# A change to a kernel

A Trainium2 kernel in Tile. Each change is traced through the code before it is run; then its result is given, and at the end why.

## The inputs

From the reference program:

~~~python
D_MODEL = 4096
BATCH = 1
SEQ = 256
DEPTH = 1
CHUNK = 64
LEFT_CHUNKS = 8
BAND = LEFT_CHUNKS + 1
ATT_WIDTH = D_MODEL // 2
CONV_WIDTH = D_MODEL - ATT_WIDTH
N_HEADS = 16
HEAD_DIM = ATT_WIDTH // N_HEADS
MAX_REL = 256
CONV_K = 31
PLE_DIM = 256
EPS = 1e-6
NEG_INF = -1e30
IN_COLS = 4 * ATT_WIDTH + 3 * CONV_WIDTH
kernel_name = "hymba_chunked_attn_conformer_conv_block"
_drawn_inputs = setup_inputs
def setup_inputs(seed: int = 0) -> dict:
    key = jax.random.key(seed)
    ks = jax.random.split(key, 20)
    n = jax.random.normal
    f = jnp.float32
    return {
        "x": n(ks[0], (BATCH, SEQ, D_MODEL), f),
        "p": n(ks[1], (DEPTH, BATCH, SEQ, PLE_DIM), f),
        "norm_in_g": 1.0 + 0.05 * n(ks[2], (DEPTH, D_MODEL), f),
        "w_in": n(ks[3], (DEPTH, D_MODEL, IN_COLS), f) * D_MODEL ** -0.5,
        "rel_table": 0.1 * n(ks[4], (DEPTH, N_HEADS, 2 * MAX_REL + 1), f),
        "w_dw": n(ks[5], (DEPTH, CONV_K, CONV_WIDTH), f) * CONV_K ** -0.5,
        "b_dw": 0.02 * n(ks[6], (DEPTH, CONV_WIDTH), f),
        "conv_ln_g": 1.0 + 0.05 * n(ks[7], (DEPTH, CONV_WIDTH), f),
        "conv_ln_b": 0.02 * n(ks[8], (DEPTH, CONV_WIDTH), f),
        "w_pw": n(ks[9], (DEPTH, CONV_WIDTH, CONV_WIDTH), f) * CONV_WIDTH ** -0.5,
        "b_pw": 0.02 * n(ks[10], (DEPTH, CONV_WIDTH), f),
        "attn_out_g": 1.0 + 0.05 * n(ks[11], (DEPTH, ATT_WIDTH), f),
        "conv_out_g": 1.0 + 0.05 * n(ks[12], (DEPTH, CONV_WIDTH), f),
        "w_out": n(ks[13], (DEPTH, D_MODEL, D_MODEL), f) * D_MODEL ** -0.5,
        "ple_norm_g": 1.0 + 0.05 * n(ks[14], (DEPTH, D_MODEL), f),
        "w_ple_gate": n(ks[15], (DEPTH, D_MODEL, D_MODEL), f) * D_MODEL ** -0.5,
        "b_ple_gate": 0.02 * n(ks[16], (DEPTH, D_MODEL), f),
        "w_ple": n(ks[17], (DEPTH, PLE_DIM, D_MODEL), f) * PLE_DIM ** -0.5,
        "final_g": 1.0 + 0.05 * n(ks[18], (D_MODEL,), f),
    }
def setup_inputs(seed=0):
    import zlib
    import numpy as np
    out = dict(_drawn_inputs(seed))
    spreads = {}
    factors = {'b_dw': 3.814,
     'conv_ln_g': 2.827,
     'conv_ln_b': 8.0,
     'b_pw': 5.087,
     'attn_out_g': 3.434,
     'conv_out_g': 3.451,
     'ple_norm_g': 27.21,
     'b_ple_gate': 64.0}
    for name, (base, spread) in spreads.items():
        noise = np.random.default_rng([zlib.crc32(name.encode()), seed]).standard_normal(out[name].shape)
        drawn = base * np.exp(spread * noise) if base else spread * noise
        out[name] = __import__('jax').numpy.asarray(drawn.astype(out[name].dtype))
    for name, factor in factors.items():
        out[name] = (out[name] * factor).astype(out[name].dtype)
    return out
~~~

## The kernel

This version passes the check below. Parts that the changes do not touch are left out, as marked.

~~~python
from collections import deque
from contextlib import ExitStack, contextmanager
from functools import partial
import concourse.bass as bass
import concourse.tile as tile
from concourse import mybir
from concourse.masks import make_identity
from concourse._compat import with_exitstack
F32 = mybir.dt.float32
F32R = mybir.dt.float32r
AF = mybir.ActivationFunctionType
ALU = mybir.AluOpType
AX = mybir.AxisListType
P = 128
NB = 512
KC = 2
WARM = (5, 3, 2)
EPS = 1e-6
NEG = -1e30
@with_exitstack
def hybrid_block(
    ctx: ExitStack,
# ... lines 23 to 43 left out
):
    nc = tc.nc
    _, T, D = x.shape
    NH = T // P
    AW = attn_out_g.shape[1]
    CW = conv_out_g.shape[1]
    H = rel_table.shape[1]
    HD = AW // H
    TAPS = w_dw.shape[1]
    PAD = TAPS - 1
    PLE = p.shape[3]
    KD = D // P
    KCW = CW // P
    GH = NB // HD
    MAXR = (rel_table.shape[2] - 1) // 2
    assert HD == P and NH == 2
    sides = [tc.nc.default_side, bass.opposite_side(tc.nc.default_side)]
    def pool(name, bufs, stack=ctx, side=0, **kw):
        return stack.enter_context(tc.tile_pool(name=name, bufs=bufs, side=sides[side], **kw))
    cpool = pool("cpool", 1)
    act = pool("act", 8)
    wpool = pool("wpool", 5)
    big = pool("big", 8)
    keep = pool("keep", 1)
    ps_acc = pool("ps_acc", 4, space=bass.MemoryType.PSUM)
    ps_tmp = pool("ps_tmp", 4, space=bass.MemoryType.PSUM)
    first_scratch, first_sums = ExitStack(), ExitStack()
    spool = pool("spool", 2, first_scratch, 1)
    upool = pool("upool", 2, first_sums)
    more = None
    def tmp_psum():
        return ps_tmp.tile([P, 512], F32, tag="tmp", name="tmp_ps")
    pin = tc.keep_in_program_order
    gin_rows = spool.tile([KD, P], F32, tag="s", name="gin_rows")
    nc.sync.dma_start(gin_rows, norm_in_g[0].rearrange("(k q) -> k q", q=P))
    o_q, o_k, o_v, o_za = 0, AW, 2 * AW, 3 * AW
    o_a, o_g, o_zc = 4 * AW, 4 * AW + CW, 4 * AW + 2 * CW
    w_in0 = w_in[0]
    x_first = act.tile([P, NH, NB], F32, tag="act", name="xin")
    def two_columns(w, kb, col, apart):
        rows = w[kb * P : (kb + 1) * P, :]
        return bass.AP(
            tensor=rows.tensor, offset=rows.offset + col,
            ap=[list(rows.ap[0]), [apart, 2], [1, NB]],
        )
    w_first = [wpool.tile([P, 2, NB], F32, tag="w", name="wt") for _ in range(2)]
    for j, col in enumerate((o_a, o_g)):
        nc.scalar.dma_start(w_first[0][:, j], w_in0[:P, col : col + NB])
    for lo, hi in ((0, P), (P, 2 * P), (2 * P, NB)):
        nc.sync.dma_start(
            x_first[:, :, lo:hi], x[0, :, lo:hi].rearrange("(h q) n -> q h n", q=P)
        )
    pin(nc.sync.dma_start(w_first[1], two_columns(w_in0, 1, o_a, o_g - o_a)))
    idle = spool.tile([P, NB], mybir.dt.bfloat16, tag="pT", name="idle")
    nc.vector.memset(idle, 0.0)
    idle_out = cpool.tile([P, 1], F32, name="idle_out")
    pin(nc.scalar.activation(idle_out, idle[:, :1], AF.Sigmoid))
    idle_ps = tmp_psum()
    def warm(n):
        for _ in range(n):
            pin(nc.tensor.matmul(idle_ps, idle[:, :P], idle, start=True, stop=True))
    warm(WARM[0])
    ident = cpool.tile([P, P], F32, name="ident")
    make_identity(nc, ident)
    mean_w = spool.tile([P, P], F32, name="mean_w", bufs=1)
    nc.gpsimd.memset(mean_w, 1.0 / CW)
    mhalf = cpool.tile([P, NH], F32, name="mhalf")
    nc.gpsimd.memset(mhalf, -0.5)
    def rsqrt(dst, src, n):
        nc.vector.tensor_scalar(dst, src, 1.0 / n, EPS, ALU.mult, ALU.add)
        nc.gpsimd.tensor_tensor(dst, dst, mhalf[:, : dst.shape[1]], ALU.pow)
    gin_ps = tmp_psum()
    pin(nc.tensor.transpose(gin_ps[:, :KD], gin_rows, ident[:KD, :KD]))
    warm(WARM[1])
    g_in = cpool.tile([P, KD], F32, name="g_in")
    pin(nc.vector.tensor_copy(g_in, gin_ps[:, :KD]))
    def big_tile(pool=None):
        return (pool or big).tile([P, 4, 2, T], F32R, tag="big", name="big_t")
    def split_from_psum(dst, i, src, scale):
        hi, lo = dst[:, i, 0, :], dst[:, i, 1, :]
        return (
            nc.scalar.activation(hi, src, AF.Identity, scale=scale),
            nc.vector.scalar_tensor_tensor(
                lo, src, scale, hi.bitcast(F32), ALU.mult, ALU.subtract
            ),
        )
    last_transpose = []
    def transposed(src, blocks, then=lambda ins: None):
        pt = tmp_psum()
        for i, b in enumerate(blocks):
            for h in range(NH):
                last_transpose[:] = [
                    nc.tensor.transpose(
                        pt[:, i * T + h * P : i * T + (h + 1) * P],
                        src[:, h, b * P : (b + 1) * P],
                        ident,
                    )
                ]
                then(*last_transpose)
        return [pt[:, i * T : (i + 1) * T] for i in range(len(blocks))]
    later = deque()
    def fill(n):
        with queued_behind(recent[1:]):
            for _ in range(min(n, len(later))):
                later.popleft()()
    def weight_parts(w, col, k0, kc, tiles=None):
        wt = wpool.tile([P, KC, NB], F32, tag="w", name="wt")
        nc.sync.dma_start(
            wt[:, :kc, :],
            w[k0 * P : (k0 + kc) * P, col : col + NB].rearrange("(k q) n -> q k n", q=P),
        )
        return parts_of(wt, kc, tiles)[0]
    def part_tiles():
        return [wpool.tile([P, KC, NB], F32R, tag=tag, name=tag, bufs=3) for tag in ("wh", "wl")]
    def parts_of(wt, kc, tiles=None):
        if tiles is None:
            tiles = part_tiles()
        wh, wl = tiles
        made = (
            nc.scalar.copy(wh[:, :kc, :], wt[:, :kc, :]),
            nc.vector.tensor_tensor(
                wl[:, :kc, :], wt[:, :kc, :], wh[:, :kc, :].bitcast(F32), ALU.subtract
            ),
        )
        recent[:] = made
        return (wh, wl), made
    recent = []
    @contextmanager
    def queued_behind(made):
        with ExitStack() as queued:
            for ins in made:
                queued.enter_context(tc.issue_after(ins.ins))
            yield
    def accumulate(acc, h, lhs, kb, wh, wl, k, kblocks, then=lambda ins: None):
        t, i = lhs[kb // 4], kb % 4
        xh = t[:, i, 0, h * P : (h + 1) * P]
        xl = t[:, i, 1, h * P : (h + 1) * P]
        for kind in range(3):
            a, b = ((xh, wh), (xl, wh), (xh, wl))[kind]
            then(
                nc.tensor.matmul(
                    acc, a, b[:, k, :],
                    start=kb == 0 and kind == 0, stop=kb == kblocks - 1 and kind == 2,
                )
            )
    def product(w, col, lhs, kblocks, pool=None, tag="acc", fills=2):
        acc = [
            (pool or ps_acc).tile([P, NB], F32, tag=tag, name=f"acc{h}") for h in range(NH)
        ]
        for k0 in range(0, kblocks, KC):
            kc = min(KC, kblocks - k0)
            wh, wl = weight_parts(w, col, k0, kc)
            for k in range(kc):
                for h in range(NH):
                    accumulate(acc[h], h, lhs, k0 + k, wh, wl, k, kblocks)
            fill(fills)
        return acc
    def sum_rows():
        return [spool.tile([P, NB], F32, tag="row", name="comb", bufs=3) for _ in range(2)]
    def combined_parts(dst, at, s, a, a01, a11, g, then=lambda ins: None):
        a00, a10 = a[:, :P], a[:, P:]
        s3, s5, s2, s4 = (s[:, i * P : (i + 1) * P] for i in range(4))
# ... lines 206 to 210 left out
        def split():
            hi, lo = dst[:, at : at + 2, 0, :], dst[:, at : at + 2, 1, :]
            src = s.rearrange("q (i t) -> q i t", t=T)
            then(nc.scalar.copy(hi, src))
            then(nc.vector.tensor_tensor(lo, src, hi.bitcast(F32), ALU.subtract))
        return split
    def combine(dst, at, pts, g):
        a, s = sum_rows()
        nc.scalar.activation(a[:, :T], pts[0], AF.Identity, scale=g[:, :1])
        combined_parts(dst, at, s, a[:, :T], pts[1][:, :P], pts[1][:, P:], g[:, 1:2])()
    def combine_again(dst, at, t, i, rows, then=lambda ins: None):
        a, s = rows
        then(
            nc.vector.tensor_tensor(
                a.rearrange("q (i t) -> q i t", t=T), t[:, i : i + 2, 0, :].bitcast(F32),
                t[:, i : i + 2, 1, :].bitcast(F32), ALU.add,
            )
        )
        return combined_parts(dst, at, s, a[:, :T], a[:, T : T + P], a[:, T + P :], 1.0, then)
    def comb_tile(combs, n_kept=0):
        if len(combs) < D // NB // 2 - 1 + n_kept:
            combs.append(big_tile(more))
        else:
            combs.append(keep.tile([P, 4, 2, T], F32R, tag="comb", name="comb_t"))
    def operand(src, g, c, tiles, combs, pool=None, combined=True):
        t = big_tile(pool)
        if c % 2 == 0:
            comb_tile(combs)
        for pair in range(2):
            blocks = (2 * pair, 2 * pair + 1)
            pts = transposed(src, blocks)
            for b, pt in zip(blocks, pts):
                split_from_psum(t, b, pt, g[:, b : b + 1])
            if pair == 0 and combined:
                combine(combs[c // 2], 2 * (c % 2), pts, g[:, :2])
        tiles.append(t)
    def pair_parts(src):
        tiles = [upool.tile([P, 2, NB], F32R, tag=tag, name=tag) for tag in ("uh", "ul")]
        return parts_of(src, 2, tiles)[0]
    def units(text):
        return [(int(u.rstrip("*+")), u[-1] if u[-1] in "*+" else "") for u in text.split()]
    dense = units("1 0* 3 2* 5 4* 6* 7 8* 9 10* 11 12* 14* 13 15")
    first = units("0 1 3 5 7 9 11 13 15 2* 8 4* 10 6* 12 14")
    early = units("1 3 5 0+ 7 9 2+ 11 13 4+ 15 8 6+ 10 12 14")
    early_six = units("1 3 5 7 0* 9 2* 11 4* 13 6* 15 8* 10* 12 14")
    early_fills = (5, 6, 1, 5, 6, 1, 5, 6, 1, 5, 6, 1, 2, 5, 5, 4)
# ... lines 257 to 260 left out
        w, col, lhs, comb, order, on_helpers, ahead=None, fills=(0,), on_begin=None, apart=NB,
        left=(), begin=None,
    ):
        c = [[ps_acc.tile([P, NB], F32, tag="acc", name=f"acc{h}{j}") for j in range(2)] for h in range(NH)]
# ... lines 265 to 267 left out
        for n, (_, seven) in enumerate(order[: len(order) - n_left]):
# ... lines 269 to 271 left out
        made, held = [], []
# ... lines 273 to 286 left out
        def add(name, x, w2, n, final, kinds=range(3), then=lambda ins: None):
            for kind in kinds:
                a, b = ((x[0], w2[0]), (x[1], w2[0]), (x[0], w2[1]))[kind]
                made.append(
                    nc.tensor.matmul(
                        banks[name], a, b, start=name not in begun,
                        stop=final and ends[name] == n and kind == 2 and not (left and name in "P2 P3 P4"),
                    )
                )
                begun.add(name)
                then(made[-1])
        def block(kb, h):
            t = lhs[kb // 4]
            return [t[:, kb % 4, q, h * P : (h + 1) * P] for q in range(2)]
        def add_plain(n, k, wh, wl, **kw):
            pair = order[n][0]
            for j in range(2):
                for h in range(NH):
                    name = (("P2", "P3"), ("P4", "X"))[h][j]
                    add(name, block(2 * pair + k, h), (wh[:, j], wl[:, j]), n, k == 1, **kw)
        sums = {}
        def sums_ahead(n):
            for m in range(n, min(n + 3, len(order))):
                if order[m][1] != "+" or m in sums:
                    continue
                ua = sums[m] = upool.tile([P, 2, NB], F32, tag="u", name="ua")
                rows = w[2 * order[m][0] * P : (2 * order[m][0] + 1) * P, :]
                step = P * rows.ap[0][0]
                def columns(first, step):
                    return bass.AP(
                        tensor=rows.tensor, offset=rows.offset + first,
                        ap=[list(rows.ap[0]), [step, 2], [1, NB]],
                    )
                nc.sync.dma_start(ua, columns(col + apart, 0))
                nc.gpsimd.dma_start(ua, columns(col, step + apart), accum_op=ALU.add)
        done, after = 0, ExitStack()
        if begin:
            done, behind = begin(add_plain)
            for ins in behind:
                after.enter_context(tc.issue_after(ins.ins))
        last_seven = max((n for n, (_, seven) in enumerate(order) if seven), default=None)
        for n, (pair, seven) in enumerate(order):
            if n < done:
# ... lines 330 to 333 left out
            for k in range(2):
                wt = wpool.tile([P, 2, NB], F32, tag="w", name="wt")
                if seven == "+" and k == 0:
                    nc.sync.dma_start(wt[:, 0], w[2 * pair * P : (2 * pair + 1) * P, col : col + NB])
                else:
                    nc.sync.dma_start(wt, two_columns(w, 2 * pair + k, col, apart))
                wts.append(wt)
            sums_ahead(n)
            if n >= len(order) - n_left:
                for k in range(2):
                    tiles = left[2 * (n - len(order) + n_left) + k]
                    held.append((2 * pair + k, parts_of(wts[k], 2, tiles and tiles())[0]))
                fill(fills[n % len(fills)])
                continue
            if not seven:
                for k in range(2):
                    add_plain(n, k, *parts_of(wts[k], 2)[0])
                fill(fills[n % len(fills)])
                continue
            begins = not helper
            if begins:
                for name in ("P1", "P5", "P7", "P6"):
                    helper[name] = ps_tmp.tile([P, NB], F32, tag="tmp", name=f"acc_{name}")
# ... lines 357 to 363 left out
            else:
                ua = upool.tile([P, 2, NB], F32, tag="u", name="ua")
# ... lines 366 to 370 left out
            if seven != "+":
                ub = upool.tile([P, 2, NB], F32, tag="u", name="ub")
# ... lines 373 to 375 left out
            recent[:] = latest
            first = len(made)
            def s_of(i):
                t, at = comb[pair] if isinstance(comb, dict) else (comb[pair // 4], pair % 4)
                return [t[:, at + i // 2, q, (i % 2) * P : (i % 2 + 1) * P] for q in range(2)]
            k0, k1 = 2 * pair, 2 * pair + 1
# ... lines 382 to 390 left out
            if begins:
                tc.add_manual_dep(
                    made[first].ins, last_transpose[0].ins.name,
                    mybir.DependencyInfo(mybir.DependencyClass.NoSync, mybir.DependencyReason.DATA),
                    reason="transposes before the helpers take their banks",
                )
            if n == last_seven:
                on_helpers(helper)
            fill(fills[n % len(fills)])
        after.close()
        return (c, add_left) if left else c
    tt, stt = nc.vector.tensor_tensor, nc.vector.scalar_tensor_tensor
    QUARTERS = ((0, 0), (1, 0), (0, 1), (1, 1))
    def helper_sums(helper, z):
        nc.scalar.copy(z[1][0], helper["P1"])
        tt(z[1][0], helper["P6"], z[1][0], ALU.add)
        tt(z[0][1], helper["P5"], z[1][0], ALU.add)
        tt(z[1][0], helper["P7"], z[1][0], ALU.add)
        tt(z[1][1], helper["P5"], z[1][0], ALU.add)
    def sum_tiles():
        t = [spool.tile([P, NH, NB], F32, tag="stage", name="z") for _ in range(2)]
        return t, [[t[j][:, h] for j in range(2)] for h in range(NH)]
    def scaled_pair(w, col, apart, order, r, fills, **kw):
        t, z = [], []
        def on_helpers(helper):
            for dst, src in zip((t, z), sum_tiles()):
                dst.extend(src)
            nc.scalar.activation(z[0][0], helper["P1"], AF.Identity, scale=r[:, :1])
            helper_sums(helper, z)
            for h, j in QUARTERS[1:]:
                nc.scalar.activation(z[h][j], z[h][j], AF.Identity, scale=r[:, h : h + 1])
        c = mixed_product(w, col, xT, xS, order, on_helpers, fills=fills, apart=apart, **kw)
        for h, j in QUARTERS:
            stt(
                z[h][j], c[h][j], r[:, h : h + 1], z[h][j],
                ALU.mult, ALU.subtract if j else ALU.add,
            )
        return t
    def square_sum(dst, src, scale=1.0):
        junk = spool.tile([P, NB], mybir.dt.bfloat16, tag="junk", name="junk", bufs=1)
        return nc.scalar.activation(junk[:, : src.shape[1]], src, AF.Square, scale=scale, accum_out=dst)
    def rstd_of(partial, n, name):
        r = cpool.tile([P, partial.shape[1]], F32, name=name)
        nc.vector.tensor_reduce(r, partial, AX.X, ALU.add)
        rsqrt(r, r, n)
        return r
    ssq_x = cpool.tile([P, NH, D // NB], F32, name="ssq_x")
    xT = []
    xS = {}
    for c in range(0, 4, 2):
        if c:
            t = upool.tile([P, 4, 2, T], F32R, tag="big", name="big_t", bufs=1)
        else:
            t = keep.tile([P, 4, 2, T], F32R, tag="comb", name="comb_t")
        xS.update({2 * c: (t, 0), 2 * c + 2: (t, 2)})
    r_x = cpool.tile([P, NH], F32, name="r_x")
    def combinations(c, then=lambda ins: None):
        rest = []
        def begin():
            rows = spool.tile([P, 2, NB], F32, tag="stage", name="comb")
            rest.append(
                combine_again(*xS[2 * c], xT[c], 0, (rows[:, 0], rows[:, 1]), then)
            )
        return begin, lambda: rest.pop()()
    def first_pairs(add):
        xin, weights, made = [x_first], [w_first], {}
        n_x = D // NB
        def load(n):
            weights.append([])
            for k in range(2):
                t = wpool.tile([P, 2, NB], F32, tag="w", name="wt")
                pin(nc.sync.dma_start(t, two_columns(w_in0, 2 * first[n][0] + k, o_a, o_g - o_a)))
                weights[n].append(t)
            if n < n_x:
                t = act.tile([P, NH, NB], F32, tag="act", name="xin")
                src = x[0, :, n * NB : (n + 1) * NB].rearrange("(h q) n -> q h n", q=P)
                pin(nc.sync.dma_start(t, src))
                xin.append(t)
        def parts(n, k):
            made[n, k], both = parts_of(weights[n][k], 2)
            for ins in both:
                pin(ins)
        def high(k, cols=slice(0, 2)):
            pin(nc.vector.tensor_copy(made[0, k][0][:, cols], w_first[k][:, cols]))
        def low(k):
            wh, wl = made[0, k]
            pin(nc.vector.tensor_tensor(wl, w_first[k], wh.bitcast(F32), ALU.subtract))
        def operands(c, *banks):
            pts = [zip(blocks, transposed(xin[c], blocks, then=pin)) for blocks in banks]
            for b, pt in (one for turn in zip(*pts) for one in turn):
                both = split_from_psum(xT[c], b, pt, g_in[:, 4 * c + b : 4 * c + b + 1])
                last[:] = [*(pin(i) for i in both), *last_transpose]
        def products(n, k, *kinds):
            for kind in kinds or (range(3),):
                add(n, k, *made[n, k], kinds=kind, then=pin)
        last = []
        sums = deque(part for c in range(1, 4) for part in combinations(c, pin))
        xT.append(big_tile())
        load(1)
        for k in range(2):
# ... lines 491 to 506 left out
        for n in range(1, n_x + 1):
# ... lines 508 to 511 left out
            for h in range(NH):
                pin(square_sum(ssq_x[:, h, n - 1 : n], xin[n - 1][:, h, :]))
            if n >= 3:
                for dst, src in parameter_loads[2 * (n - 3) : 2 * (n - 2)]:
                    pin(nc.scalar.dma_start(dst, src))
            if n == n_x:
                parameters(pin)
# ... lines 519 to 521 left out
            if n < n_x:
                xT.append(big_tile())
                operands(n, (0, 1), (2, 3))
                parts(n + 1, 1)
            if n == n_x - 1:
                behind[:] = last
            products(n, 1, *split)
        nc.vector.tensor_reduce(r_x, ssq_x, AX.X, ALU.add)
        rsqrt(r_x, r_x, D)
        later.extend(combinations(0))
        return n_x + 1, behind
    rows = [(conv_ln_g, KCW), (conv_ln_b, KCW), (b_dw, KCW), (attn_out_g, AW // P),
            (conv_out_g, KCW), (ple_norm_g, KD)]
    n_rows = sum(n for _, n in rows)
    at = [sum(n for _, n in rows[:i]) for i in range(len(rows))]
    prm_rows = spool.tile([n_rows, P], F32, tag="s", name="prm_rows")
    DWC = 4
    DWR = TAPS * KCW // DWC
    dw_rows = spool.tile([DWR, DWC, P], F32, tag="hd", name="dw_rows", bufs=5)
    taps = w_dw[0].rearrange("t (b j q) -> (t b) j q", j=DWC, q=P)
    parameter_loads = [
        (prm_rows[r0 : r0 + n, :], src[0].rearrange("(k q) -> k q", q=P))
        for (src, n), r0 in zip(rows, at)
    ] + [
        (dw_rows[lo:hi], taps[lo:hi])
        for lo, hi in ((0, DWR // 32 * 32), (DWR // 32 * 32, DWR))
    ]
    prm = cpool.tile([P, n_rows], F32, name="prm")
    ln_g, ln_b, bdw, ga, gc, gp = (prm[:, a : a + n] for a, (_, n) in zip(at, rows))
    dw = spool.tile([P, KCW, TAPS], F32, name="dw", bufs=1)
    def parameters(then):
# ... lines 553 to 570 left out
    def conv_tap(cv, uT, i, b, k):
        if k == PAD:
            nc.vector.tensor_scalar(
                cv[:, i, :], uT[:, i, :], dw[:, b, k : k + 1], bdw[:, b : b + 1], ALU.mult, ALU.add
            )
        else:
            nc.vector.scalar_tensor_tensor(
                cv[:, i, PAD - k :], uT[:, i, : T + k - PAD], dw[:, b, k : k + 1],
                cv[:, i, PAD - k :], ALU.mult, ALU.add,
            )
    def more_combinations(pair):
        if pair in (7, 9):
            c = (pair + 1) // 2
            xS[2 * c] = act.tile([P, 2, 2, T], F32R, tag="act", name="comb_x"), 0
            later.extendleft(reversed(combinations(c)))
    def glu_conv(c):
        if c == 0:
            sg, gate = scaled_pair(
                w_in0, o_a, o_g - o_a, first, r_x, (1,), begin=first_pairs
            )
        else:
            last = c == CW // NB - 1
            sg, gate = scaled_pair(
                w_in0, o_a + c * NB, o_g - o_a, *((early_six, r_x, six_fills) if last else (early, r_x, early_fills)),
                ahead=more_combinations if last else None,
            )
        for h in range(NH):
            nc.scalar.activation(gate[:, h, :], gate[:, h, :], AF.Sigmoid)
            tt(sg[:, h, :], sg[:, h, :], gate[:, h, :], ALU.mult)
        uT = spool.tile([P, 4, T], F32, tag="hd", name="uT", bufs=5)
        for pair in range(2):
            pt = tmp_psum()
            for i in range(2):
                for h in range(NH):
                    b = 2 * pair + i
                    nc.tensor.transpose(
                        pt[:, i * T + h * P : i * T + (h + 1) * P],
                        sg[:, h, b * P : (b + 1) * P],
                        ident,
                    )
            nc.scalar.copy(
                uT[:, 2 * pair : 2 * pair + 2, :], pt.rearrange("q (i t) -> q i t", t=T)
            )
        cv = act.tile([P, 4, T], F32, tag="act", name="cv")
        for i in range(4):
            for k in reversed(range(TAPS)):
                later.append(partial(conv_tap, cv, uT, i, 4 * c + i, k))
        conv.append(cv)
    uS = []
    def layer_norm_swish():
        add = nc.vector.tensor_tensor
        st = {}
        def hd_tile(name):
            return spool.tile([P, 4, T], F32, tag="hd", name=name, bufs=5)
        def fold(s):
            add(s[:, :2, :], s[:, :2, :], s[:, 2:, :], ALU.add)
            add(s[:, 0, :], s[:, 0, :], s[:, 1, :], ALU.add)
            return s[:, 0, :]
        def stat(key, m, scale=1.0):
            st[key] = cpool.tile([P, T], F32, tag="ln_stat", name=key)
            nc.scalar.activation(st[key], m, AF.Identity, scale=scale)
        def mean(s):
            m = tmp_psum()
            nc.tensor.matmul(m[:, :T], mean_w, fold(s), start=True, stop=True)
            stat("mu", m[:, :T])
        def total(c):
            if c == 0:
                st["s"] = hd_tile("lnsum")
                add(st["s"], conv[0], conv[1], ALU.add)
            elif c > 1:
                add(st["s"], st["s"], conv[c], ALU.add)
        def center(c, i):
            cv = conv[c]
            nc.vector.tensor_tensor(cv[:, i, :], cv[:, i, :], st["mu"], ALU.subtract)
        def square(c):
            s = hd_tile("sq")
            nc.scalar.activation(s, conv[c], AF.Square)
            if c == 0:
                st["q"] = s
            else:
                add(st["q"], st["q"], s, ALU.add)
        def variance(s):
            s = fold(s)
            m = tmp_psum()
            for h in range(NH):
                nc.tensor.matmul(
                    m[:, h : h + 1], s[:, h * P : (h + 1) * P], mean_w[:, :1],
                    start=True, stop=True,
                )
            st["r"] = cpool.tile([P, NH], F32, name="r_ln")
            rsqrt(st["r"], m[:, :NH], 1)
        def spread(s):
            m = tmp_psum()
            for h in range(NH):
                d = s[:, 0, h * P : (h + 1) * P]
                nc.vector.tensor_scalar(d, ident, st["r"][:, h : h + 1], None, ALU.mult)
                nc.tensor.matmul(m[:, h * P : (h + 1) * P], mean_w, d, start=True, stop=True)
            stat("rs", m[:, :T], float(CW))
        def swish(c, i):
            cv, b = conv[c], 4 * c + i
            nc.vector.tensor_tensor(cv[:, i, :], cv[:, i, :], st["rs"], ALU.mult)
            nc.scalar.activation(
                cv[:, i, :], cv[:, i, :], AF.Silu,
                scale=ln_g[:, b : b + 1], bias=ln_b[:, b : b + 1],
            )
        def split(c, i):
            if i == 0:
                assert more is not None
                uS.append(big_tile(more))
            hi, lo = uS[c][:, i, 0, :], uS[c][:, i, 1, :]
            nc.scalar.copy(hi, conv[c][:, i, :])
            nc.vector.tensor_tensor(lo, conv[c][:, i, :], hi.bitcast(F32), ALU.subtract)
        n = len(conv)
        rest = [lambda: None] * 4
        later.extend(partial(total, c) for c in range(n))
        later.append(lambda: mean(st["s"]))
        later.extend(rest)
        for c in range(n):
            later.extend(partial(center, c, i) for i in range(4))
            later.append(partial(square, c))
        later.append(lambda: variance(st["q"]))
        later.extend(rest)
        later.append(lambda: spread(st["s"]))
        later.extend(rest)
        for c in range(n):
            later.extend(partial(swish, c, i) for i in range(4))
        for c in range(n):
            later.extend(partial(split, c, i) for i in range(4))
    y_a = []
    ssq_a = cpool.tile([P, NH, AW // NB], F32, name="ssq_a")
    def to_heads(st, name):
        t = spool.tile([P, GH, T], F32, tag="hd", name=name, bufs=5)
        for pair in range(GH // 2):
            pt = tmp_psum()
            for i in range(2):
                for h in range(NH):
                    b = 2 * pair + i
                    nc.tensor.transpose(
                        pt[:, i * T + h * P : i * T + (h + 1) * P],
                        st[:, h, b * P : (b + 1) * P],
                        ident,
                    )
            nc.scalar.copy(
                t[:, 2 * pair : 2 * pair + 2, :], pt.rearrange("q (i t) -> q i t", t=T)
            )
        return t
    def attention(g, qT, kT, v, bias):
        y = act.tile([P, NH, NB], F32, tag="act", name="y_a")
        for hd in range(GH):
            sp = tmp_psum()
            nc.tensor.matmul(sp[:, :P], qT[:, hd, :P], kT[:, hd, :P], start=True, stop=True)
            nc.tensor.matmul(sp[:, P : P + T], qT[:, hd, P:], kT[:, hd, :], start=True, stop=True)
            s = spool.tile([P, P + T], F32, tag="s", name="s")
            nm = spool.tile([P, NH], F32, tag="nm", name="nm")
            den = spool.tile([P, NH], F32, tag="den", name="den")
            for h, (lo, hi) in enumerate(((0, P), (P, P + T))):
                n = hi - lo
                nc.vector.scalar_tensor_tensor(
                    s[:, lo:hi], sp[:, lo:hi], HD ** -0.5, bias[:, hd, n - 1 :: -1],
                    ALU.mult, ALU.add,
                )
                nc.vector.tensor_reduce(nm[:, h : h + 1], s[:, lo:hi], AX.X, ALU.max, negate=True)
                nc.scalar.activation(
                    s[:, lo:hi], s[:, lo:hi], AF.Exp, bias=nm[:, h : h + 1],
                    accum_out=den[:, h : h + 1],
                )
            nc.vector.reciprocal(den, den)
            pt = tmp_psum()
            for j in range(3):
                nc.tensor.transpose(pt[:, j * P : (j + 1) * P], s[:, j * P : (j + 1) * P], ident)
            pT = spool.tile([P, 3 * P], F32, tag="pT", name="pT")
            nc.scalar.copy(pT, pt[:, : 3 * P])
            o = tmp_psum()
            vc = slice(hd * HD, (hd + 1) * HD)
            nc.tensor.matmul(o[:, :HD], pT[:, :P], v[:, 0, vc], start=True, stop=True)
            nc.tensor.matmul(o[:, HD : 2 * HD], pT[:, P : 2 * P], v[:, 0, vc], start=True, stop=False)
            nc.tensor.matmul(o[:, HD : 2 * HD], pT[:, 2 * P :], v[:, 1, vc], start=False, stop=True)
            for h in range(NH):
                nc.scalar.activation(
                    y[:, h, vc], o[:, h * HD : (h + 1) * HD], AF.Identity, scale=den[:, h : h + 1]
                )
        for h in range(NH):
            square_sum(ssq_a[:, h, g : g + 1], y[:, h, :])
        y_a.append(y)
    def heads(g):
        nonlocal more
        bias = spool.tile([P, GH, T], F32, tag="hd", name="bias", bufs=5)
        span = 2 * MAXR + 1
        nc.sync.dma_start(
            bias,
            bass.AP(
                tensor=rel_table.tensor,
                offset=rel_table.offset + g * GH * span + MAXR + P - (T - 1),
                ap=[[1, P], [span, GH], [1, T]],
            ),
        )
        nc.gpsimd.memset(bias[: P // 2, :, : P // 2], NEG)
        q, k = scaled_pair(w_in0, o_q + g * NB, o_k - o_q, early, r_x, (4,) if g == n_g - 1 else early_fills)
        qT, kT = to_heads(q, "qT"), to_heads(k, "kT")
        if g == n_g - 1:
            first_sums.close()
            more = pool("more", 4)
        accv = product(w_in0, o_v + g * NB, xT, KD)
        v = spool.tile([P, NH, NB], F32, tag="hd", name="v", bufs=5)
        for h in range(NH):
            nc.scalar.activation(v[:, h, :], accv[h], AF.Identity, scale=r_x[:, h : h + 1])
        attention(g, qT, kT, v, bias)
    n_g = H // GH
    assert n_g == CW // NB
    glu_conv(0)
    for g in range(n_g):
        if g + 1 < n_g:
            glu_conv(g + 1)
        else:
            layer_norm_swish()
        heads(g)
    r_a = rstd_of(ssq_a, AW, "r_a")
    def broadcast_row(src, n0, n, **kw):
        kw = kw or dict(tag="row", bufs=3)
        t = spool.tile([P, n], F32, name="row", **kw)
        nc.sync.dma_start(
            t, bass.AP(tensor=src.tensor, offset=src.offset + n0, ap=[[0, P], [1, n]])
        )
        return t
    fill(len(later))
    point = units("1 3 4 5 0* 6 2* 7"), units("0 1 2 3 4 5 6 7")
    uC = {}
    for c in range(2):
        uC[2 * c] = act.tile([P, 2, 2, T], F32R, tag="act", name="comb_u"), 0
        scratch = spool.tile([P, 2, NB], F32, tag="stage", name="comb")
        combine_again(*uC[2 * c], uS[c], 0, (scratch[:, 0], scratch[:, 1]))()
    first_scratch.close()
    spool = upool = pool("lpool", 2, side=1)
    y_c = []
    ssq_c = cpool.tile([P, NH, CW // NB], F32, name="ssq_c")
    for c0, order in zip(range(0, CW // NB, 2), point):
        row = broadcast_row(b_pw, c0 * NB, 2 * NB, tag="stage")
        rows = [row[:, j * NB : (j + 1) * NB] for j in range(2)]
        ys, z = [], []
        def y_tiles():
            ys.extend(act.tile([P, NH, NB], F32, tag="act", name="y_c") for _ in range(2))
        def on_helpers(helper):
            y_tiles()
            z.extend([ys[j][:, h, :] for j in range(2)] for h in range(NH))
            tt(z[0][0], helper["P1"], rows[0], ALU.add)
            helper_sums(helper, z)
            for h, j in QUARTERS[1:]:
                tt(z[h][j], z[h][j], rows[j], ALU.subtract if j else ALU.add)
        acc = mixed_product(w_pw[0], c0 * NB, uS, uC, order, on_helpers)
        if not z:
            y_tiles()
        for h, j in QUARTERS:
            y = ys[j][:, h, :]
            if z:
                tt(y, acc[h][j], y, ALU.subtract if j else ALU.add)
            else:
                tt(y, acc[h][j], rows[j], ALU.add)
            square_sum(ssq_c[:, h, c0 + j : c0 + j + 1], y)
        y_c.extend(ys)
    nc.scalar.activation(idle_out, ssq_c[:, 0, 1:2], AF.Silu)
    r_c = rstd_of(ssq_c, CW, "r_c")
    xS = [xS[0][0]]
    for c in range(2, D // NB):
        if c % 2 == 0:
            comb_tile(xS, 1)
        combine_again(xS[c // 2], 2 * (c % 2), xT[c], 0, sum_rows())()
    def gated(ys, c0, col, r_y, order, ahead):
        _, z = sum_tiles()
        def on_helpers(helper):
            nc.scalar.copy(z[0][0], helper["P1"])
            helper_sums(helper, z)
        acc = mixed_product(w_in0, col + c0 * NB, xT, xS, order, on_helpers, ahead=ahead, fills=(2,))
        for h, j in QUARTERS:
            zz, y = z[h][j], ys[c0 + j][:, h, :]
            tt(zz, acc[h][j], zz, ALU.subtract if j else ALU.add)
            nc.scalar.activation(zz, zz, AF.Silu, scale=r_x[:, h : h + 1])
            later.append(partial(stt, y, y, r_y[:, h : h + 1], zz, ALU.mult, ALU.mult))
    def before_last(make):
        return lambda pair: make(0) if pair == dense[-1][0] else None
    yT, yS = [], []
    def y_ahead(pair):
        while len(yT) < min(pair // 2 + 2, D // NB):
            c = len(yT)
            if c == D // NB - 2:
                fill(len(later))
            y, g, at = (y_a[c], ga, 4 * c) if c < len(y_a) else (y_c[c - len(y_a)], gc, 4 * (c - len(y_a)))
            operand(
                y, g[:, at : at + 4], c, yT, yS, None if c else more, combined=c < D // NB - 1
            )
        if pair == late[9][0]:
            rest = []
            later.append(
                lambda: rest.append(combine_again(yS[-1], 2, yT[-1], 0, sum_rows()))
            )
            later.append(lambda: rest.pop()())
    for ys, o_z, r_y in ((y_a, o_za, r_a), (y_c, o_zc, r_c)):
        for c0 in range(0, len(ys), 2):
            last = ys is y_c and c0 + 2 == len(ys)
            gated(
                ys, c0, o_z, r_y, dense,
                before_last(y_ahead) if last else None,
            )
    hs, hT, hS = [], [], []
    pT = []
    def embedding():
        pin = spool.tile([P, NH, PLE], F32, tag="row", name="pin", bufs=3)
        nc.sync.dma_start(pin, p[0, 0].rearrange("(h q) n -> q h n", q=P))
        pT.append(big_tile(more))
        for b, pt in enumerate(transposed(pin, range(PLE // P))):
            split_from_psum(pT[0], b, pt, 1.0)
    def h_ahead(pair):
        while len(hT) < min(pair // 2 + 2, D // NB):
            c = len(hT)
            operand(hs[c], gp[:, 4 * c : 4 * c + 4], c, hT, hS)
            if len(hT) == D // NB:
                embedding()
    ssq_h = cpool.tile([P, NH, D // NB], F32, name="ssq_h")
    for c0 in range(0, D // NB, 2):
        for j in range(2):
            hc = act.tile([P, NH, NB], F32, tag="act", name="hc")
# ... lines 891 to 895 left out
        def on_helpers(helper):
            _, z = sum_tiles()
            h00, h01, h10, h11 = (hs[c0 + j][:, h, :] for h in range(NH) for j in range(2))
            tt(h00, helper["P1"], h00, ALU.add)
            helper_sums(helper, z)
            tt(h01, h01, z[0][1], ALU.subtract)
            tt(h10, h10, z[1][0], ALU.add)
            tt(h11, h11, z[1][1], ALU.subtract)
        acc = mixed_product(
            w_out[0], c0 * NB, yT, yS, dense if c0 else late, on_helpers,
            ahead=y_ahead if c0 == 0 else before_last(h_ahead) if c0 + 2 == D // NB else None,
            fills=(2,),
        )
        for h, j in QUARTERS:
            hc = hs[c0 + j][:, h, :]
            tt(hc, acc[h][j], hc, ALU.add)
            later.append(partial(square_sum, ssq_h[:, h, c0 + j : c0 + j + 1], hc))
    fill(len(later))
    r_h = rstd_of(ssq_h, D, "r_h")
    n_f = D // NB
    ssq_f = cpool.tile([P, NH, n_f + 2], F32, name="ssq_f")
    nc.vector.memset(ssq_f[:, :, :1], EPS)
    square_f = partial(square_sum, scale=D ** -0.5)
    def gated_pair(c0, order, ahead):
        _, z = sum_tiles()
        rows, fgs = [], []
        def on_begin():
            rows.extend(broadcast_row(b_ple_gate, (c0 + j) * NB, NB) for j in range(2))
        def on_helpers(helper):
            stt(z[0][0], helper["P1"], r_h[:, :1], rows[0], ALU.mult, ALU.add)
            helper_sums(helper, z)
            for h, j in QUARTERS[1:]:
                zz = z[h][j]
                stt(
                    zz, zz, r_h[:, h : h + 1], rows[j],
                    ALU.mult, ALU.subtract if j else ALU.add,
                )
            fgs.extend(broadcast_row(final_g, (c0 + j) * NB, NB) for j in range(2))
        acc = mixed_product(
            w_ple_gate[0], c0 * NB, hT, hS, order, on_helpers, ahead=ahead, fills=(4,),
            on_begin=on_begin,
        )
        pacc = [
            product(w_ple[0], (c0 + j) * NB, pT, PLE // P, pool=ps_tmp, tag="tmp", fills=0)
            for j in range(2)
        ]
# ... lines 942 to 951 left out
    for c0 in range(0, n_f - 2, 2):
        gated_pair(c0, dense if c0 else late, None if c0 else h_ahead)
    c0 = n_f - 2
    _, z = sum_tiles()
    def kept():
        t = big_tile(more).rearrange("q a b t -> q (a b t)")
        return [
            t[:, i * 2 * NB : (i + 1) * 2 * NB].rearrange("q (j n) -> q j n", n=NB)
            for i in range(2)
        ]
    rows, fgs = [], []
    def on_begin():
        rows.extend(broadcast_row(b_ple_gate, (c0 + j) * NB, NB) for j in range(2))
    def scaled(h, j):
        zz = z[h][j]
        return stt(zz, zz, r_h[:, h : h + 1], rows[j], ALU.mult, ALU.subtract if j else ALU.add)
    def on_helpers(helper):
        stt(z[0][0], helper["P1"], r_h[:, :1], rows[0], ALU.mult, ALU.add)
        helper_sums(helper, z)
        fgs.extend(broadcast_row(final_g, (c0 + j) * NB, NB) for j in range(2))
    acc, add_left = mixed_product(
        w_ple_gate[0], c0 * NB, hT, hS, final, on_helpers, fills=(4,), on_begin=on_begin,
        left=[None] * 3 + [kept] * 3,
    )
    fill(len(later))
    w_p = []
    for j in range(2):
        wt = wpool.tile([P, 2, NB], F32, tag="w", name="wt")
# ... lines 980 to 983 left out
    def embedded(h, j):
        pacc = ps_tmp.tile([P, NB], F32, tag="tmp", name="pacc")
        for k in range(PLE // P):
            accumulate(pacc, h, pT, k, *w_p[j], k, PLE // P, then=pin)
        return pacc
    def gate(h, j, a, op, cols=slice(0, NB)):
        gt = z[h][j][:, cols]
        pin(stt(gt, a, r_h[:, h : h + 1], gt, ALU.mult, op))
        pin(nc.scalar.activation(gt, gt, AF.Sigmoid))
    def add_gated(h, j, pacc, at, cols=slice(0, NB)):
        gt, hc = z[h][j][:, cols], hs[c0 + j][:, h, cols]
        pin(tt(gt, pacc[:, cols], gt, ALU.mult))
        pin(tt(hc, hc, gt, ALU.add))
        return partial(square_f, ssq_f[:, h, at : at + 1], hc)
    def weigh(h, j):
        pin(tt(z[h][j], hs[c0 + j][:, h, :], fgs[j], ALU.mult))
    end = cpool.tile([P, 2, NH], F32, name="end")
    def sum_of(h, at):
        s = end[:, 0, h : h + 1]
        pin(nc.vector.tensor_reduce(s, ssq_f[:, h, :at], AX.X, ALU.add))
        return s
    def rstd_with(h, s, at):
        r = end[:, 1, h : h + 1]
        pin(tt(r, ssq_f[:, h, at : at + 1], s, ALU.add))
        nc.gpsimd.tensor_tensor(r, r, mhalf[:, :1], ALU.pow)
        return r
    def store(h, r, blocks=range(n_f)):
        for c in blocks:
            t = hs[c][:, h, :] if c < c0 else z[h][c - c0]
            if c % 2:
                pin(nc.scalar.activation(t, t, AF.Identity, scale=r))
            else:
                pin(nc.vector.tensor_scalar(t, t, r, None, ALU.mult))
            nc.sync.dma_start(out[0, h * P : (h + 1) * P, c * NB : (c + 1) * NB], t)
# ... lines 1018 to 1036 left out
    for i, cols in enumerate(halves):
        part = ps_acc.tile([P, NB], F32, tag="acc", name="part")
# ... lines 1039 to 1051 left out
_INS = ['x', 'p', 'norm_in_g', 'w_in', 'rel_table', 'w_dw', 'b_dw', 'conv_ln_g', 'conv_ln_b',
        'w_pw', 'b_pw', 'attn_out_g', 'conv_out_g', 'w_out', 'ple_norm_g', 'w_ple_gate',
        'b_ple_gate', 'w_ple', 'final_g']
_OUTS = [((1, 256, 4096), 'float32')]
def kernel(**inputs):
# ... lines 1057 to 1063 left out
    for name in _INS:
        a = _np.ascontiguousarray(inputs[name])
        arrays[f"in_{name}_dram"] = a
        args.append(nc.dram_tensor(f"in_{name}_dram", a.shape, _mybir.dt.from_np(a.dtype), kind="ExternalInput").ap())
    for i, (shape, dtype) in enumerate(_OUTS):
        dt = _mybir.dt.from_np(_np.dtype(dtype))
        args.append(nc.dram_tensor(f"out_{i}_dram", shape, dt, kind="ExternalOutput").ap())
# ... lines 1071 to 1076 left out
~~~

## The check

Each version is built for the chip and then run in the instruction-level simulator with its race detector on. The run must end, and the outputs must be finite and agree with the reference within bounds. A version can fail by a data race, a semaphore race, a deadlock, NaN or inf, wrong values, a read of memory that it has not written, or a refusal by the build. The simulator fills memory that was never written with NaN and refuses most reads of bytes that still belong to an earlier tile. Tile gives a tile its slot at its first write; tiles of one tag take their slots in the order in which the code first writes them, while other ready work may be reordered; a deadlock over slots is found when the kernel is built.

## Change 1, to the kernel above

~~~diff
--- before.py
+++ after.py
@@ -407,13 +407,14 @@
         tt(z[0][1], helper["P5"], z[1][0], ALU.add)
         tt(z[1][0], helper["P7"], z[1][0], ALU.add)
         tt(z[1][1], helper["P5"], z[1][0], ALU.add)
-    def sum_tiles():
-        t = [spool.tile([P, NH, NB], F32, tag="stage", name="z") for _ in range(2)]
+    def sum_tiles(**kw):
+        kw = kw or dict(tag="stage")
+        t = [spool.tile([P, NH, NB], F32, name="z", **kw) for _ in range(2)]
         return t, [[t[j][:, h] for j in range(2)] for h in range(NH)]
-    def scaled_pair(w, col, apart, order, r, fills, **kw):
+    def scaled_pair(w, col, apart, order, r, fills, home={}, **kw):
         t, z = [], []
         def on_helpers(helper):
-            for dst, src in zip((t, z), sum_tiles()):
+            for dst, src in zip((t, z), sum_tiles(**home)):
                 dst.extend(src)
             nc.scalar.activation(z[0][0], helper["P1"], AF.Identity, scale=r[:, :1])
             helper_sums(helper, z)
@@ -770,11 +771,21 @@
         if g == n_g - 1:
             first_sums.close()
             more = pool("more", 4)
-        accv = product(w_in0, o_v + g * NB, xT, KD)
-        v = spool.tile([P, NH, NB], F32, tag="hd", name="v", bufs=5)
-        for h in range(NH):
-            nc.scalar.activation(v[:, h, :], accv[h], AF.Identity, scale=r_x[:, h : h + 1])
-        attention(g, qT, kT, v, bias)
+        if g == 0:
+            values.extend(
+                scaled_pair(
+                    w_in0, o_v, NB, early, r_x, early_fills, home=dict(tag="hd", bufs=5)
+                )
+            )
+        elif g > 1:
+            accv = product(w_in0, o_v + g * NB, xT, KD)
+            values.append(spool.tile([P, NH, NB], F32, tag="hd", name="v", bufs=5))
+            for h in range(NH):
+                nc.scalar.activation(
+                    values[g][:, h, :], accv[h], AF.Identity, scale=r_x[:, h : h + 1]
+                )
+        attention(g, qT, kT, values[g], bias)
+    values = []
     n_g = H // GH
     assert n_g == CW // NB
     glu_conv(0)
~~~

### Trace

1. The diff, in order.
 - `sum_tiles(**kw)`: the two `z` tiles [128, 2, 512] F32 take pool arguments; the default is still tag `stage`.
 - `scaled_pair(..., home={})`: passes `home` to `sum_tiles` inside `on_helpers`.
 - `heads`: `product` for v is replaced. At g == 0 one `scaled_pair` over columns `o_v` and `o_v + NB` writes two tiles of tag `hd` (bufs=5). At g == 1 nothing is computed. At g > 1 the old product runs, with v kept in `values`.
 - `attention` reads `values[g]`; `values = []` is added after the function.

2. Defaults and names. `home={}` gives `kw = {}`, so `kw or dict(tag="stage")` keeps tag `stage` for the other callers, including the bare `sum_tiles()` calls. `values` is a closure variable bound before the first `heads(0)`. `scaled_pair` returns `t`, a list of two tiles, so `values[0]` and `values[1]` exist after g = 0, and the appends at g = 2 and g = 3 land at indices 2 and 3. These close.

3. Values and shapes. With `apart=NB`, the columns are `o_v` for j = 0 and `o_v + 512` for j = 1, which are the v columns for g = 0 and g = 1. `r[:, h : h + 1]` is the same `r_x` scale that the old activation applied. Does `sums_ahead` add the right columns? It loads `col + apart` and accumulates columns `col` and `col + step + apart` with step 0 on that path by the printed AP `columns(first, step)`: block pairs are stepped by `P * row`. It receives apart = 512 as an ordinary number; its formula does not depend on the larger distance. Arithmetic closes as far as the printed lines go; `mixed_product` is partly left out.

4. Space. An `hd` slot holds [P, 4, T] F32 = 4 * 256 * 4 = 4096 bytes per partition; `z` is 2 * 512 * 4 = 4096 bytes. The tag does not grow. `upool` closes only at g == 3, so it is open at g = 0. Closes.

5. Slots of tag `hd`, five in all. The question is who holds them when the two `z` tiles of the v pair are first written in `heads(0)`. The order of calls is `glu_conv(0)`, `glu_conv(1)`, `heads(0)`. The candidates are `dw_rows`, uT of c = 0, uT of c = 1, `bias`, `qT`, `kT`, then z0 and z1. `bias`, `qT` and `kT` are all read by `attention(0)`, which comes after the v pair. `dw_rows` is taken as consumed by `parameters` in the first stage; that code is left out, and it can only add pressure.

6. Lifetime of uT. Its last reader is a `conv_tap` in `later`. Each `glu_conv` appends 4 * 31 = 124 taps, and each `fill` pops from the front.
 - The taps of c = 0 are appended after the product of `glu_conv(0)`. Its earlier fills can only take the two entries of `combinations(0)`: seven pairs remain after done = 9, with one fill each, so those two go.
 - `glu_conv(1)` uses `early_fills`: 5+6+1 four times is 48, then 2+5+5+4 = 16, total 64. Remaining: 124 - 64 = 60.
 - 124 more are appended: 184.
 - The q/k pair of `heads(0)` (g is not n_g - 1 = 3) pops 64: 120 left. The 60 taps of c = 0 are done, and 4 of c = 1 are done.
 So uT of c = 0 is free before the v pair, while uT of c = 1 still has 120 readers.

7. The v pair itself. `early` has its last `+` at index 12 (6+), where `on_helpers` runs before that trip's fill. The fills of trips 0 to 11 pop 48: 72 taps left. The holders are uT(1), `bias`, `qT`, `kT`: four slots. z0 is first written by `nc.scalar.activation(z[0][0], helper["P1"], ...)` and takes the fifth. z1 is first written by `tt(z[0][1], helper["P5"], z[1][0], ALU.add)` and needs a sixth. In the old code the fifth was v and there was no sixth tile, which agrees with bufs=5.

8. Can a slot come free before that write? `bias`, `qT`, `kT`: their releases depend on `attention(0)`, namely the score matmuls and the bias add for every head. Could these run ahead of the v write by reordering? For the first head the scores need only q, k and bias, but `sp`, `pt` and `o` need `ps_tmp` banks. At this point P1, P5, P7 and P6 hold all four `ps_tmp` slots. P5 and P7 are read by `helper_sums` instructions behind the z1 write: `tt(z[1][0], helper["P7"], z[1][0], ALU.add)` overwrites the value that the z[0][1] line reads, so it must follow it. Only P1 and P6 can be released early. Two banks allow `sp` and `pt` for a head, but `o` multiplies by `v[:, 0, vc]`, i.e. `values[0]`, which is t[0], whose final value needs the last `stt` and for h = 1 the blocked chain. The last head's scores therefore never free `qT`, `kT` and `bias` first: `o` tiles pile up unwritten in tag order before later heads' `sp`. That route closes.

9. uT(1). Its 72 remaining taps: trips 12 to 15 of the v pair pop 16, leaving 56, issued in program text only in `glu_conv(2)`. Could those run early on VectorE? `fill` places them under `queued_behind(recent[1:])`, so they follow the VectorE half of `parts_of` for a weight of `glu_conv(2)`. Tags `wh` and `wl` have three slots each, released by matmuls. Those matmuls write `ps_acc` tiles, four slots, all four held by `c` of the v pair until its closing `stt(z[h][j], c[h][j], ...)`. Quarters (0,1) and (1,1) write into t[1], so they need the missing slot, and (1,0) needs the chain behind z[0][1]. The first trip of `glu_conv(2)` allows about two weight splits, five taps; the next trip needs a fourth split and so a matmul into four fresh banks. At most a handful of the 56 taps can pass.

10. The cycle closes: z1 waits for a slot from uT(1), or from bias/qT/kT; uT(1) waits for taps behind weights of `glu_conv(2)`; those wait for `ps_acc` banks; the banks wait for `stt` into z1. The others wait for `attention(0)`, which waits for the v pair. A correction to step 7's caution: if `dw_rows` were still live the shortage would only be larger, so the left-out part does not help.

11. Remaining places. `values[1]` would stay live through `glu_conv(2)` and `heads(1)`, adding further pressure on the same tag. No new operand breaks a rule: `z` is SBUF F32, written by ScalarE and VectorE.

12. Forecast: the arithmetic and space hold, but six `hd` tiles must be live at once with five slots, and each holder's release lies behind the blocked write on every order. The cycle should be found when the kernel is built, before any value is computed.

Verdict before the run: it deadlocks (chance of passing: 5 in 100).

### Result

The version deadlocked.

~~~text
DeadlockException: Deadlock detected!
Tile z_3047 (needed by I-3051, InstTensorTensor from kernel.py::407) is waiting for a slot of tag 'hd' of pool 'spool' (bufs=5); all of that tag's slots are held by bias_1750, kT_2469, qT_2456, uT_1736, z_3046.
Tile ua_3603 (needed by I-3604, InstDMACopy from kernel.py::320) is waiting for a slot of tag 'u' of pool 'upool' (bufs=2); all of that tag's slots are held by ua_3339, ua_3473.
Tile wh_3358 (needed by I-3360, InstTensorCopy from kernel.py::163) is waiting for a slot of tag 'wh' (without tag= or offset=, a tile's tag is its name) of pool 'wpool' (bufs=3); all of that tag's slots are held by wh_3298, wh_3314, wh_3342.
Tile acc10_3292 (needed by I-3305, InstMatmult from kernel.py::291) is waiting for a slot of tag 'acc' of pool 'ps_acc' (bufs=4); all of that tag's slots are held by acc00_3290, acc01_2483, acc10_2484, acc11_2485.
Tile wt_3469 (needed by I-3470, InstDMACopy from kernel.py::339) is waiting for a slot of tag 'w' of pool 'wpool' (bufs=5); all of that tag's slots are held by wt_3337, wt_3380, wt_3382, wt_3417, wt_3419.
Tile tmp_ps_3236 (needed by I-3237, InstMatmult from kernel.py::722) is waiting for a slot of tag 'tmp' of pool 'ps_tmp' (bufs=4); all of that tag's slots are held by acc_P5_2614, acc_P7_2615, tmp_ps_3205, tmp_ps_3230.
If the tiles on a line above must be live at the same time, raise bufs= for their tag or give some of them another tag.
  line 1082, in kernel: with _tile.TileContext(nc) as tc:
~~~

## Trying a fix

Step 7 found it: z_3047, first written at line 407, is the sixth hd tile beside bias_1750, kT_2469, qT_2456, uT_1736 and z_3046. The change's home sets that tag; act has room. One fill(8) at g == 1 also restores the old tap backlog of 52.

~~~diff
--- before.py
+++ after.py
@@ -408,7 +408,7 @@
         tt(z[1][0], helper["P7"], z[1][0], ALU.add)
         tt(z[1][1], helper["P5"], z[1][0], ALU.add)
-    def sum_tiles(**kw):
+    def sum_tiles(pool=None, **kw):
         kw = kw or dict(tag="stage")
-        t = [spool.tile([P, NH, NB], F32, name="z", **kw) for _ in range(2)]
+        t = [(pool or spool).tile([P, NH, NB], F32, name="z", **kw) for _ in range(2)]
         return t, [[t[j][:, h] for j in range(2)] for h in range(NH)]
     def scaled_pair(w, col, apart, order, r, fills, home={}, **kw):
@@ -775,7 +775,9 @@
             values.extend(
                 scaled_pair(
-                    w_in0, o_v, NB, early, r_x, early_fills, home=dict(tag="hd", bufs=5)
+                    w_in0, o_v, NB, early, r_x, early_fills, home=dict(pool=act, tag="act")
                 )
             )
+        elif g == 1:
+            fill(8)
         elif g > 1:
             accv = product(w_in0, o_v + g * NB, xT, KD)
~~~

In heads(0) hd then holds four tiles of five, while act holds cv twice, two values and y_a: five of eight; heads(1) reaches about seven. No byte is added, since both tiles are 4096 bytes. With fill(8), heads(1) leaves 124 - 64 - 8 = 52 entries as before, so the layer-norm squares keep their places before kT and v. Left-out lines of mixed_product and the rounding of v through the combined products remain the risk. Chance of passing: 86 in 100.

The patched version passed the check.

The run confirms that the two value tiles fit in `act`, and that `hd` and the left-out lines of `mixed_product` hold no second fault that the check finds; the patched version was not run on a chip. The patch cures the fault and keeps the paired product. It gives up two of the eight `act` slots while the values live. `fill(8)` was not tested alone, and its use rests on left-out `six_fills`, so it is not proven necessary.

## Why change 1 failed

The rule, from the slot rule stated for the check, is that tiles which must be live together need as many slots as there are tiles, unless a holder's last reader can run before the blocked first write. Before the change only one `v` was made in each `heads`, by `product` and after `qT` and `kT`, so the same five slots were enough.

On a chip. The build stops while the instructions are being ordered, so no program exists and nothing reaches a chip.

The trace in hindsight. The forecast was right; step 7 decided it, with the tap counts of steps 6 and 7 (184, then 120, then 72) holding.

Step 3, "with step 0 on that path": the accumulating load uses `step = P * rows.ap[0][0]`; 0 belongs to the other load.

Step 8, "`o` tiles pile up unwritten": the first `o` matmul reads `v[:, 0]`, which needs just the (0,0) `stt` on P1's sum and no z1. By spacing, `tmp_ps_3205` and `tmp_ps_3230` are likely two `o` tiles already written.

Step 9, "all four held by `c` of the v pair": three were; `acc00_3290` had taken the fourth. Its "two weight splits" of the first trip hold: by the numbering they are `wh_3298` and `wh_3314`, while `wh_3342` is the next trip's first and the blocked `wh_3358` is the fourth.

Step 5's doubt about `dw_rows`, which step 10 wrongly calls step 7's, rested on left-out lines and is settled: it holds no slot.

To carry over. When a change moves tiles to a shared tag or computes two results at once, list every tile of that tag alive at each new first write, and trace whether each holder's last reader lies behind that write.
